# A change to a kernel

A Trainium2 kernel in raw Bass. Each change is traced through the code before it is run; then its result is given, and at the end why.

## The inputs

From the reference program:

~~~python
D_MODEL = 2048
BATCH = 1
SEQ = 256
DEPTH = 1
CHUNK = 64
MEM_LEN = 256
Q_BLOCK = 128
TOKEN_BLOCK = 128
EPS = 1e-6
ROPE_THETA = 10000.0
A_WIDTH = D_MODEL // 2
A_HEADS = 8
A_HEAD_DIM = A_WIDTH // A_HEADS
IDX_HEADS = 16
IDX_DIM = 64
TOP_K_MAX = 256
POOL_WIDTH = D_MODEL // 4
POOL_WINDOWS = (2, 4, 8, 16)
POOL_GROUP = POOL_WIDTH // 4
M_WIDTH = D_MODEL // 4
M_HEADS = 4
M_HEAD_DIM = M_WIDTH // M_HEADS
IN_SPLITS = (A_WIDTH, A_WIDTH, A_WIDTH, IDX_HEADS * IDX_DIM, IDX_DIM, IDX_HEADS, POOL_WIDTH, M_WIDTH)
IN_WIDTH = 3 * A_WIDTH + IDX_HEADS * IDX_DIM + IDX_DIM + IDX_HEADS + POOL_WIDTH + M_WIDTH
MIX_WIDTH = A_WIDTH + POOL_WIDTH + M_WIDTH
PEER_HEADS = 8
N_KEYS = 128
N_EXPERTS = N_KEYS * N_KEYS
PEER_TOPK = 16
PEER_KEY_DIM = 256
kernel_name = 'hybrid_dsa_pool_mem_peer_block'
_drawn_inputs = setup_inputs
def setup_inputs(seed: int = 0) -> dict:
    key = jax.random.key(seed)
    ks = jax.random.split(key, 20)
    f32 = jnp.float32
    def nrm(k, shape, scale):
        return jax.random.normal(k, shape, f32) * scale
    def gain(k, shape):
        return 1.0 + 0.02 * jax.random.normal(k, shape, f32)
    L = DEPTH
    return {
        'x': jax.random.normal(ks[0], (BATCH, SEQ, D_MODEL), f32),
        'mem': jax.random.normal(ks[1], (BATCH, MEM_LEN, D_MODEL), f32),
        'attn_norm_gain': gain(ks[2], (L, D_MODEL)),
        'w_in': nrm(ks[3], (L, D_MODEL, IN_WIDTH), D_MODEL ** -0.5),
        'q_norm_gain': gain(ks[4], (L, A_HEAD_DIM)),
        'k_norm_gain': gain(ks[5], (L, A_HEAD_DIM)),
        'pool_w': nrm(ks[6], (L, len(POOL_WINDOWS), POOL_GROUP, POOL_GROUP), POOL_GROUP ** -0.5),
        'pool_scale': gain(ks[7], (L, POOL_WIDTH)),
        'mem_norm_gain': gain(ks[8], (L, D_MODEL)),
        'w_mem_kv': nrm(ks[9], (L, D_MODEL, 2 * M_WIDTH), D_MODEL ** -0.5),
        'mq_norm_gain': gain(ks[10], (L, M_HEAD_DIM)),
        'mk_norm_gain': gain(ks[11], (L, M_HEAD_DIM)),
        'w_out': nrm(ks[12], (L, MIX_WIDTH, D_MODEL), MIX_WIDTH ** -0.5),
        'ffn_norm_gain': gain(ks[13], (L, D_MODEL)),
        'peer_w_q': nrm(ks[14], (L, D_MODEL, PEER_HEADS * PEER_KEY_DIM), D_MODEL ** -0.5),
        'peer_sub_keys_1': nrm(ks[15], (L, N_KEYS, PEER_KEY_DIM // 2), (PEER_KEY_DIM // 2) ** -0.5),
        'peer_sub_keys_2': nrm(ks[16], (L, N_KEYS, PEER_KEY_DIM // 2), (PEER_KEY_DIM // 2) ** -0.5),
        'peer_u': nrm(ks[17], (L, N_EXPERTS, D_MODEL), D_MODEL ** -0.5),
        'peer_v': nrm(ks[18], (L, N_EXPERTS, D_MODEL), 0.5),
    }
def setup_inputs(seed=0):
    import zlib
    import numpy as np
    out = dict(_drawn_inputs(seed))
    spreads = {}
    factors = {'q_norm_gain': 14.053,
     'k_norm_gain': 11.666,
     'mem_norm_gain': 6.411,
     'mq_norm_gain': 6.713,
     'mk_norm_gain': 7.367,
     'pool_scale': 8.0,
     'ffn_norm_gain': 5.012}
    for name, (base, spread) in spreads.items():
        noise = np.random.default_rng([zlib.crc32(name.encode()), seed]).standard_normal(out[name].shape)
        drawn = base * np.exp(spread * noise) if base else spread * noise
        out[name] = jnp.asarray(drawn.astype(out[name].dtype))
    for name, factor in factors.items():
        out[name] = (out[name] * factor).astype(out[name].dtype)
    return out
~~~

## The kernel

This version passes the check below. Parts that the changes do not touch are left out, as marked.

~~~python
from contextlib import ExitStack
import concourse.bass as bass
from concourse import mybir
import numpy as np
F32 = mybir.dt.float32
F32R = mybir.dt.float32r
U32 = mybir.dt.uint32
ALU = mybir.AluOpType
ACT = mybir.ActivationFunctionType
AX_X = mybir.AxisListType.X
P = 128
D = 2048
S = 256
TB = S // P
KT = D // P
EPS = 1e-6
A_HEADS, M_HEADS, IDX_HEADS = 8, 4, 16
UNIT = 2048
C = 512
CHUNKS = [("km", 0, 0, C), ("vm", 0, 512, C),
          ("qm", 1, 4688, C), ("qi", 1, 3072, C), ("qi", 1, 3584, C), ("ki", 1, 4096, 80), ("q", 1, 0, C),
          ("k", 1, 1024, C), ("q", 1, 512, C), ("k", 1, 1536, C), ("v", 1, 2048, C), ("v", 1, 2560, C),
          ("pu", 1, 4176, C)]
NC = len(CHUNKS)
UNITS_OF = [4 if ch[3] == C else 1 for ch in CHUNKS]
FIRST_OF = [sum(UNITS_OF[:c]) for c in range(NC + 1)]
CHUNK_OF = [c for c in range(NC) for _ in range(UNITS_OF[c])]
N_X = FIRST_OF[2]
N_KI = FIRST_OF[5]
N_OUT = FIRST_OF[-1]
N_WQ = N_OUT + 16
N_EXP = N_WQ + 16
QTR = 32
QUARTERS = P // QTR
N_ALL = N_EXP + 2 * QUARTERS * QTR
NORMED = [c for c in range(NC) if CHUNKS[c][0] in ("q", "k", "qm", "km")]
TR_CHUNKS = [c for c in range(NC) if CHUNKS[c][0] in ("qi", "ki", "q", "k", "qm", "km")]
TR_STEPS = sorted((FIRST_OF[c + 1] + 2 + part, c, part) for c in TR_CHUNKS for part in range(2)
                  if not (CHUNKS[c][0] == "ki" and part == 0))
TR_AT = {slot: t for t, (slot, _, _) in enumerate(TR_STEPS)}
TR_DONE = {(c, part): t + 1 for t, (_, c, part) in enumerate(TR_STEPS)}
IDX_AT = {26 + g: g for g in range(8)}
TOP_AT = (35, 36, 37, 38)
HEAD_SLOTS = [16 + i for i in range(M_HEADS)] + [39 + i for i in range(A_HEADS)]
HEADS = len(HEAD_SLOTS)
LOGIT_AT = {x: i for i, x in enumerate(HEAD_SLOTS)}
PROBT_AT = {x + 1: i for i, x in enumerate(HEAD_SLOTS)}
AV_AT = {x + 2: i for i, x in enumerate(HEAD_SLOTS)}
XSQ_SLOT = 2
PEER_HEADS, PEER_K = 8, 16
SLOTS = PEER_HEADS * PEER_K
GT = 8
GROUPS = S // GT
EXP_TILE = 10
SLOT_TILE = 15
ROUTE = 16
PAIR_AT = (7, 11)
ADD_ORDER = (1, 0, 2, 3, 4, 5, 6, 7)
NOT_ADMISSIBLE = -1e38
TAKEN = -3e38
ATT_SCALE = 128.0 ** -0.5
IDX_SCALE = 64.0 ** -0.5
def u_first(q):
    return N_EXP + 2 * QTR * q
def v_first(q):
    return u_first(q) + QTR
def pool_share(n):
    return 1536 if N_OUT + 2 <= n < N_EXP + ROUTE + 2 else 1024
def build(nc, a, out):
    with ExitStack() as ctx:
        def sb(name, shape, dt=F32):
            return ctx.enter_context(nc.sbuf_tensor(name, shape, dt))
        def sem(name):
            return ctx.enter_context(nc.semaphore(name))
        resid = sb("resid", [P, TB, D])
        big = sb("big", [P, 2 * QTR * S])
        XT = sb("XT", [P, KT, 2, S], F32R)
        raw = sb("raw", [P, 2, UNIT])
        hi = sb("hi", [P, 2, UNIT], F32R)
        lo = sb("lo", [P, 2, UNIT], F32R)
# ... lines 81 to 126 left out
        def mixed_of(i):
            return qmT[:, i, :] if i < M_HEADS else qT[:, i - M_HEADS, :]
# ... lines 129 to 135 left out
        i1T, i2T = scr[:, 2048:2304], scr[:, 2304:2560]
        gT = scr[:, 2560:3072].rearrange("p (n t) -> p n t", n=2)
# ... lines 138 to 148 left out
        bank = [ctx.enter_context(nc.psum_tensor(f"bank{i}", [P, 512], F32)) for i in range(8)]
# ... lines 150 to 158 left out
        pe_used = sem("pe_used")
# ... lines 160 to 188 left out
        comb_done = sem("comb_done")
# ... lines 190 to 195 left out
        slots_psum = sem("slots_psum")
        slots_evac = sem("slots_evac")
        gsplit_done = sem("gsplit_done")
# ... lines 199 to 203 left out
        prod_done = sem("prod_done")
        ah_done = sem("ah_done")
        al_done = sem("al_done")
        v_added = sem("v_added")
        out_done = sem("out_done")
        dve_step = sem("dve_step")
        block = ctx.enter_context(nc.Block())
        def xt_before(r):
            return KT * r
        @block.sync
        def _(sp):
            def load_unit(n, slot, src):
                if not (isinstance(n, int) and n < 2):
                    sp.wait_ge(hi_done, n - 1)
                    sp.wait_ge(lo_dve_done, n - 1)
                    sp.wait_ge(lo_pool_done, n - 1)
                sp.dma_start(raw[:, slot, 0:src.shape[-1]], src).then_inc(raw_in[slot], 16)
# ... lines 221 to 238 left out
                    for s in range(2):
                        load_unit(i * 2 + (n0 + s), (n0 + s) % 2,
                                  a["v"][:, bass.ds(i * 2 + (q * QTR + s), 1), :].rearrange("p o f -> p (o f)"))
            for i, x in enumerate(ADD_ORDER):
                b, c = x // 4, x % 4
                sp.wait_ge(v_added, 8 * (QUARTERS - 1) + i + 1)
                sp.dma_start(out[b * P:(b + 1) * P, c * C:(c + 1) * C], resid[:, b, c * C:(c + 1) * C])\
                    .then_inc(out_done, 16)
            sp.wait_ge(out_done, 16 * 4 * TB)
        @block.gpsimd
        def _(pool):
            def lo_pool(n, slot, share):
                pool.wait_ge(hi_done, n + 1)
                if not (isinstance(n, int) and n < 2):
                    pool.wait_ge(pe_used, n - 1)
                nc.gpsimd.tensor_tensor(lo[:, slot, 0:share], raw[:, slot, 0:share], hi[:, slot, 0:share].bitcast(F32),
                                        ALU.subtract).then_inc(lo_pool_done, 1)
            def lo_pool_range(first, end):
                with pool.Fori(0, (end - first) // 2) as i:
                    for s in range(2):
                        lo_pool(i * 2 + (first + s), (first + s) % 2, pool_share(first))
            def weigh(g_abs, t0, s):
                pool.wait_ge(oh2_eq, g_abs + 1)
                o = oh2[:, s, :, :, :]
                nc.gpsimd.tensor_tensor(o, o, gT[:, :, bass.ds(t0, GT)].rearrange("p n t -> p t n").unsqueeze(3)
                                        .to_broadcast([P, GT, 2, QTR]), ALU.mult).then_inc(oh2_done, 1)
            lo_pool(0, 0, pool_share(0))
            lo_pool(1, 1, pool_share(1))
            lo_pool_range(2, 10)
            pool.wait_ge(xt_psum, 8)
            pool.dma_start(poolM, a["c_pool"]).then_inc(poolm_in, 16)
            lo_pool_range(10, N_OUT + 1)
            lo_pool(N_OUT + 1, (N_OUT + 1) % 2, pool_share(N_OUT + 1))
            lo_pool_range(N_OUT + 2, N_EXP + ROUTE + 2)
            pool.wait_ge(gsplit_done, 1)
            for s in range(2):
                weigh(s, s * GT, s)
            with pool.Fori(0, (QTR - ROUTE) // 2 - 1) as i:
                for s in range(2):
                    n = N_EXP + ROUTE + 2 + s
                    lo_pool(i * 2 + n, n % 2, pool_share(n))
                    for r in range(2):
                        weigh(i * 4 + (2 * s + r + 2), i * (4 * GT) + (2 * s + r + 2) * GT, r)
            for s in range(2):
                n = N_EXP + QTR + s
                lo_pool(n, n % 2, pool_share(n))
                if s == 0:
                    for g in range(GROUPS - 2, GROUPS):
                        weigh(g, g * GT, g % 2)
            for q in range(QUARTERS):
                if q >= 1:
                    for s in range(2):
                        weigh(q * GROUPS + s, s * GT, s)
                    n0 = u_first(q) + 2
                    with pool.Fori(0, QTR // 2 - 1) as i:
                        for s in range(2):
                            lo_pool(i * 2 + (n0 + s), (n0 + s) % 2, pool_share(n0))
                            weigh(i * 2 + (q * GROUPS + s + 2), i * (2 * GT) + (s + 2) * GT, s)
                    for s in range(2):
                        n = n0 + QTR - 2 + s
                        lo_pool(n, n % 2, pool_share(n))
                n0 = v_first(q) + 2
                lo_pool_range(n0, n0 + QTR if q < QUARTERS - 1 else N_ALL)
        @block.scalar
        def _(act):
            def make_hi(n):
                act.wait_ge(raw_in[n % 2], 16 * (n // 2 + 1))
                if n >= 2:
                    act.wait_ge(pe_used, n - 1)
                nc.scalar.activation(hi[:, n % 2, :], raw[:, n % 2, :], ACT.Copy).then_inc(hi_done, 1)
            def make_hi_loop(i, n0):
                act.wait_ge(raw_in[n0 % 2], i * 16 + 16 * (n0 // 2 + 1))
                act.wait_ge(pe_used, i * 2 + (n0 - 1))
                nc.scalar.activation(hi[:, n0 % 2, :], raw[:, n0 % 2, :], ACT.Copy).then_inc(hi_done, 1)
            def square(src, junk, b, o):
                return nc.scalar.activation(junk, src, ACT.Square, accum_out=ssq[:, b, o:o + 1])
            def row_std(r):
                act.wait_ge(var_done, r + 1)
                nc.scalar.activation(rstd[:, r, :], var, ACT.Sqrt).then_inc(std_done, 1)
            def xt_high(psum_round, xt_round, gain):
                for k in range(KT):
                    act.wait_ge(xt_psum, 8 * psum_round + k // 2 + 1)
                    src = bank[4 + k // 2 % 4][:, (k % 2) * S:(k % 2 + 1) * S]
                    nc.scalar.activation(XT[:, k, 0, :], src, ACT.Copy, scale=gains[:, gain, k:k + 1]).then_inc(xt_hi, 1)
# ... lines 323 to 337 left out
            def head_std(c):
                act.wait_ge(hvar_done, NORMED.index(c) + 1)
                nc.scalar.activation(hstat[:, 2, :], hstat[:, 1, :], ACT.Sqrt).then_inc(hstd_done, 1)
# ... lines 341 to 351 left out
            def index_relu(g):
                act.wait_ge(idx_psum, g + 1)
                if g >= 1:
                    act.wait_ge(idx_added, g)
                for h in range(2):
                    ins = nc.scalar.activation(relu[:, h, :, :], bank[6 + h][:, :].rearrange("p (j s) -> p j s", j=2),
                                               ACT.Relu, scale=IDX_SCALE)
                ins.then_inc(idx_relu, 1)
            def exponentials(i):
                act.wait_ge(logit_masked, i + 1)
                for b in range(TB):
                    ins = nc.scalar.activation(prob[:, i % 2, b, :], prob[:, i % 2, b, :], ACT.Exp,
                                               bias=astat[:, i % 2, 0, b:b + 1], accum_out=astat[:, i % 2, 1, b:b + 1])
                ins.then_inc(prob_exp, 1)
            def evac_probT(i):
                act.wait_ge(probT_psum, i + 1)
                if i >= 2:
                    act.wait_ge(av_psum, i - 1)
                nc.scalar.activation(probT[:, i % 2, :, :], bank[7][:, :].rearrange("p (b s) -> p b s", b=TB),
                                     ACT.Copy).then_inc(probT_evac, 1)
            def evac_av(i):
                act.wait_ge(av_psum, i + 1)
                nc.scalar.activation(mixed_of(i), bank[5][:, 0:S], ACT.Copy).then_inc(av_evac, 1)
# ... lines 375 to 436 left out
            def load_gelu_table(i):
                nc.scalar.activation(table_junk[:, i:i + 1], ident[:, 0:1], ACT.Gelu)
            def gelu(i, j0, q):
                act.wait_ge(comb_done, i * 2 + (16 + q * QTR + j0 + 1))
                nc.scalar.activation(acts[:, bass.ds(i * 2 + j0, 1), :], comb[:, (u_first(q) + j0) % 2, :].unsqueeze(1), ACT.Gelu)\
                    .then_inc(gelu_done, 1)
            for q in range(QUARTERS):
                n0 = u_first(q)
                if q == 0:
                    load_gelu_table(0)
                    for first, end in ((0, EXP_TILE), (EXP_TILE, SLOT_TILE // 2 * 2)):
                        with act.Fori(0, (end - first) // 2) as i:
                            for s in range(2):
                                make_hi_loop(i, n0 + first + s + 2)
                                gelu(i, first + s, 0)
                        if end == EXP_TILE:
                            act.wait_ge(pick_shift, 1)
                            nc.scalar.activation(pick, pick, ACT.Exp).then_inc(pick_exp, 1)
                            load_gelu_table(1)
                    for j in range(SLOT_TILE // 2 * 2, ROUTE):
                        if j == SLOT_TILE:
                            for x, dst in enumerate((i1T, i2T)):
                                act.wait_ge(slots_psum, x + 1)
                                nc.scalar.activation(dst, bank[4 + x][:, 0:S], ACT.Copy).then_inc(slots_evac, 1)
                        make_hi(n0 + j + 2)
                        gelu(0, j, 0)
                    with act.Fori(0, (QTR - ROUTE) // 2) as i:
                        for s in range(2):
                            make_hi_loop(i, n0 + ROUTE + s + 2)
                            gelu(i, ROUTE + s, 0)
                else:
                    with act.Fori(0, QTR // 2) as i:
                        for s in range(2):
                            make_hi_loop(i, n0 + s + 2)
                            gelu(i, s, q)
                n0 = v_first(q)
                for s in range(2):
                    act.wait_ge(prod_done, q * QTR + s + 1)
                    nc.scalar.activation(ah[:, s, :], prod[:, s, :], ACT.Copy).then_inc(ah_done, 1)
                with act.Fori(0, QTR // 2 - 1) as i:
                    for s in range(2):
                        make_hi_loop(i, n0 + s + 2)
                        act.wait_ge(prod_done, i * 2 + (q * QTR + s + 3))
                        nc.scalar.activation(ah[:, s, :], prod[:, s, :], ACT.Copy).then_inc(ah_done, 1)
                if q < QUARTERS - 1:
                    for s in range(2):
                        make_hi(n0 + QTR + s)
        @block.vector
        def _(dve):
            steps = [0]
            def step(ins):
                steps[0] += 1
                ins.then_inc(dve_step, 1)
            def steps_but(k):
                dve.wait_ge(dve_step, steps[0] - k)
            def link(ins):
                step(ins)
                steps_but(0)
            tt = nc.vector.tensor_tensor
            def lo_dve(n, slot, share):
                dve.wait_ge(hi_done, n + 1)
                if not (isinstance(n, int) and n < 2):
                    dve.wait_ge(pe_used, n - 1)
                tt(lo[:, slot, share:UNIT], raw[:, slot, share:UNIT], hi[:, slot, share:UNIT].bitcast(F32),
                   ALU.subtract).then_inc(lo_dve_done, 1)
            def row_rstd(r):
                dve.wait_ge(ssq_done, r + 1)
                sums = ssq[:, :, 0]
                if r == 2:
                    link(nc.vector.tensor_reduce(ssum, ssq, AX_X, ALU.add))
                    sums = ssum
                nc.vector.tensor_scalar(var, sums, 1.0 / D, EPS, ALU.mult, ALU.add).then_inc(var_done, 1)
                dve.wait_ge(std_done, r + 1)
                nc.vector.reciprocal(rstd[:, r, :], rstd[:, r, :]).then_inc(rstd_done, 1)
                dve.wait_ge(rstd_done, r + 1)
            def xt_low(xt_round, gain):
                for k in range(KT):
                    dve.wait_ge(xt_hi, xt_before(xt_round) + (k | 1) + 1)
                    src = bank[4 + k // 2 % 4][:, (k % 2) * S:(k % 2 + 1) * S]
                    nc.vector.scalar_tensor_tensor(XT[:, k, 1, :], src, gains[:, gain, k:k + 1],
                                                   XT[:, k, 0, :].bitcast(F32), ALU.mult, ALU.subtract).then_inc(xt_lo, 1)
            def heads_a(c):
                z = zt[:, c % 2].rearrange("p b (h d) -> p (b h) d", d=P)
                t = tmpA.rearrange("p (h d) -> p h d", d=P)
                dve.wait_ge(z_evac, c + 1)
                link(tt(t, z, z, ALU.mult))
                link(nc.vector.tensor_reduce(hstat[:, 0, :], t, AX_X, ALU.add))
                nc.vector.tensor_scalar(hstat[:, 1, :], hstat[:, 0, :], 1.0 / P, EPS, ALU.mult, ALU.add)\
                    .then_inc(hvar_done, 1)
            def signal_ready(ins, c):
                ins.then_inc(z_ready, 1)
                dve.wait_ge(z_ready, TR_CHUNKS.index(c) + 1)
# ... lines 529 to 575 left out
            def take_eight(b):
                link(nc.vector.max(top8, score[:, b, :]))
                link(nc.vector.match_replace(score[:, b, :], top8, score[:, b, :], TAKEN))
# ... lines 579 to 658 left out
            def add_halves(b):
                nc.vector.tensor_reduce(comb[:, b, :], bank[b][:, :].rearrange("p (n t) -> p t n", n=2), AX_X, ALU.add)\
                    .then_inc(comb_done, 1)
            def combine_query(m):
                if m >= 2:
                    dve.wait_ge(key_psum, m - 1)
                dve.wait_ge(pe_used, N_WQ + m + 1)
                add_halves((N_WQ + m) % 2)
            def combine_tile(j, q, b):
                if not (isinstance(j, int) and q == 0 and j < 2):
                    dve.wait_ge(gelu_done, j + (q * QTR - 1))
                dve.wait_ge(pe_used, j + (u_first(q) + 1))
                add_halves(b)
            def key_list(m, b):
                return keysc[:, m % 2, b, :], v16[:, b, m, :], ix16[:, b, m, :]
            def pair_list(b, h):
                step(tt(cand[:, b, :].rearrange("p (a c) -> p a c", a=16),
                        v16[:, b, 2 * h, :].unsqueeze(2).to_broadcast([P, 16, 16]),
                        v16[:, b, 2 * h + 1, :].unsqueeze(1).to_broadcast([P, 16, 16]), ALU.add))
                return cand[:, b, :], pick[:, b, h, :], ci[:, b, 16 * h:16 * h + 16]
# ... lines 679 to 696 left out
            def positions():
                nc.vector.tensor_copy(ixf, ix16)
                pairs = ci.rearrange("p b (h k) -> p (b h) k", h=8)
                halves = cab.rearrange("p b (h w) k -> p (b h) w k", w=2)
                nc.vector.tensor_single_scalar(halves[:, :, 0, :], pairs, 4, ALU.logical_shift_right)
                link(nc.vector.tensor_single_scalar(halves[:, :, 1, :], pairs, 15, ALU.bitwise_and))
                link(nc.vector.tensor_copy(abf, cab))
            def entries(b, first, end):
                for a in range(first, end):
                    ins = nc.vector.scalar_tensor_tensor(
                        sel[:, a, :, :], abf[:, b, :, :], float(a),
                        ixf[:, b, :, a].unsqueeze(2).to_broadcast([P, 16, 16]), ALU.is_equal, ALU.mult)
                link(ins)
            def picked(b, which):
                nc.vector.tensor_reduce(isel[:, which, b, :].rearrange("p (h k) -> p h k", h=8),
                                        sel.rearrange("p a (h w) k -> p w h k a", w=2)[:, which], AX_X, ALU.add).then_inc(slots_picked, 1)
                dve.wait_ge(slots_picked, 2 * b + which + 1)
            def take_weights(g_abs, t0, s):
                dve.wait_ge(g_psum, g_abs + 1)
                nc.vector.tensor_reduce(gts[:, bass.ds(t0 * QTR, GT * QTR)].rearrange("p (t j) -> p t j", j=QTR),
                                        bank[2 + s][:, :].rearrange("p (t n j) -> p t j n", t=GT, n=2), AX_X, ALU.add)\
                    .then_inc(g_evac, 1)
            def one_hots(t0, s, q):
                tt(oh2[:, s, :, :, :], iota[:, q * QTR:(q + 1) * QTR].unsqueeze(1).unsqueeze(1).to_broadcast([P, GT, 2, QTR]),
                   i2T[:, bass.ds(t0, GT)].unsqueeze(2).unsqueeze(3).to_broadcast([P, GT, 2, QTR]),
                   ALU.is_equal).then_inc(oh2_eq, 1)
                tt(oh1[:, s, :, :], iota.unsqueeze(1).to_broadcast([P, GT, P]),
                   i1T[:, bass.ds(t0, GT)].unsqueeze(2).to_broadcast([P, GT, P]), ALU.is_equal).then_inc(oh1_done, 1)
            for j in range(ROUTE):
# ... lines 726 to 753 left out
                    link(tt(pick, pick, gsum.unsqueeze(3).to_broadcast([P, TB, 8, 16]), ALU.mult))
                if j == 13:
                    picked(1, 1)
                if j == SLOT_TILE:
                    dve.wait_ge(slots_psum, 3)
                    link(nc.vector.tensor_copy(gT[:, 0, :].bitcast(F32R), bank[6][:, 0:S]))
                    tt(gT[:, 1, :], bank[6][:, 0:S], gT[:, 0, :], ALU.subtract).then_inc(gsplit_done, 1)
                    dve.wait_ge(slots_evac, 2)
                    for s in range(2):
                        one_hots(s * GT, s, 0)
            with dve.Fori(0, (QTR - ROUTE) // 2 - 1) as i:
                for s in range(2):
                    n = N_EXP + ROUTE + s
                    combine_tile(i * 2 + (ROUTE + s), 0, n % 2)
                    lo_dve(i * 2 + (n + 2), n % 2, pool_share(n + 2))
                    for r in range(2):
                        take_weights(i * 4 + (2 * s + r), i * (4 * GT) + (2 * s + r) * GT, r)
                        one_hots(i * (4 * GT) + (2 * s + r + 2) * GT, r, 0)
            for s in range(2):
                n = N_EXP + QTR - 2 + s
                combine_tile(QTR - 2 + s, 0, n % 2)
                lo_dve(n + 2, n % 2, pool_share(n + 2))
                for r in range(2):
                    g = GROUPS - 4 + 2 * s + r
                    take_weights(g, g * GT, r)
                    if s == 0:
                        one_hots((g + 2) * GT, r, 0)
            for q in range(QUARTERS):
                if q >= 1:
                    for s in range(2):
                        one_hots(s * GT, s, q)
                    n0 = u_first(q)
                    with dve.Fori(0, QTR // 2 - 1) as i:
                        for s in range(2):
                            combine_tile(i * 2 + s, q, (n0 + s) % 2)
                            lo_dve(i * 2 + (n0 + s + 2), (n0 + s) % 2, pool_share(n0))
                            take_weights(i * 2 + (q * GROUPS + s), i * (2 * GT) + s * GT, s)
                            one_hots(i * (2 * GT) + (s + 2) * GT, s, q)
                    for s in range(2):
                        n = n0 + QTR - 2 + s
                        combine_tile(QTR - 2 + s, q, n % 2)
                        lo_dve(n + 2, n % 2, pool_share(n0))
                        g = GROUPS - 2 + s
                        take_weights(q * GROUPS + g, g * GT, s)
                def weighted(j, s):
                    if not isinstance(j, int):
                        j = bass.ds(j, 1)
                        x, g = acts[:, j, :].rearrange("p o t -> p (o t)"), gts_tj[:, :, j].rearrange("p t o -> p (t o)")
                    else:
                        x, g = acts[:, j, :], gts_tj[:, :, j]
                    tt(prod[:, s, :], x, g, ALU.mult).then_inc(prod_done, 1)
                def weighted_low(count, s):
                    dve.wait_ge(ah_done, count)
                    tt(al[:, s, :], prod[:, s, :], ah[:, s, :].bitcast(F32), ALU.subtract).then_inc(al_done, 1)
                dve.wait_ge(g_evac, (q + 1) * GROUPS)
                dve.wait_ge(gelu_done, q * QTR + 2)
                for s in range(2):
                    weighted(s, s)
                for s in range(2):
                    weighted_low(q * QTR + s + 1, s)
                dve.wait_ge(gelu_done, (q + 1) * QTR)
                n0 = v_first(q)
                with dve.Fori(0, QTR // 2 - 1) as i:
                    for s in range(2):
                        dve.wait_ge(al_done, i * 2 + (q * QTR + s + 1))
# ... lines 819 to 822 left out
                    for s in range(2):
                        n = n0 + QTR + s
                        lo_dve(n, n % 2, pool_share(n))
                dve.wait_ge(pe_used, n0 + QTR)
                for x in ADD_ORDER:
                    r = resid[:, x // 4, (x % 4) * C:(x % 4 + 1) * C]
                    tt(r, r, bank[x][:, :], ALU.add).then_inc(v_added, 1)
        @block.tensor
        def _(pe):
            def unit_there(n):
                pe.wait_ge(hi_done, n + 1)
                pe.wait_ge(lo_dve_done, n + 1)
                pe.wait_ge(lo_pool_done, n + 1)
# ... lines 836 to 902 left out
            def transpose_probs(i):
                pe.wait_ge(prob_ready, i + 1)
                if i >= 1:
                    pe.wait_ge(probT_evac, i)
                for k in range(TB):
                    for b in range(TB):
                        ins = nc.tensor.transpose(bank[7][:, k * S + b * P:k * S + (b + 1) * P],
                                                  prob[:, i % 2, b, k * P:(k + 1) * P], ident)
                ins.then_inc(probT_psum, 1)
            def times_v(i):
                pe.wait_ge(probT_evac, i + 1)
                if i >= 1:
                    pe.wait_ge(av_evac, i)
                h = i - M_HEADS
                pe.wait_ge(z_evac, 2 if i < M_HEADS else 11 if h < 4 else 12)
                for k in range(TB):
                    vv = vm_sb[:, k, i * P:(i + 1) * P] if h < 0 else v_sb[:, k, h * P:(h + 1) * P]
                    ins = nc.tensor.matmul(bank[5][:, 0:S], vv, probT[:, i % 2, k, :], start=(k == 0), stop=(k == TB - 1))
                ins.then_inc(av_psum, 1)
# ... lines 922 to 998 left out
            def tile(j, q, n0):
                unit_there(j + u_first(q))
                pe.wait_ge(comb_done, j + (16 + q * QTR - 1))
                expert_products(n0 % 2, n0 % 2)
            def group(g_abs, s):
                pe.wait_ge(oh1_done, g_abs + 1)
                pe.wait_ge(oh2_done, g_abs + 1)
                if not (isinstance(g_abs, int) and g_abs < 2):
                    pe.wait_ge(g_evac, g_abs - 1)
                for t in range(GT):
                    ins = nc.tensor.matmul(bank[2 + s][:, 2 * t * QTR:2 * (t + 1) * QTR], oh1[:, s, t, :],
                                           oh2[:, s, t, :, :].rearrange("p n j -> p (n j)"), start=True, stop=True)
                ins.then_inc(g_psum, 1)
            def v_products(n, slot, s, first, last):
                unit_there(n)
                for b in range(TB):
                    xh, xl = ah[:, s, b * P:(b + 1) * P], al[:, s, b * P:(b + 1) * P]
                    for c in range(4):
                        vh, vl = hi[:, slot, c * C:(c + 1) * C], lo[:, slot, c * C:(c + 1) * C]
                        o = bank[4 * b + c][:, :]
                        nc.tensor.matmul(o, xh, vh, start=first, stop=False, skip_group_check=True)
                        nc.tensor.matmul(o, xh, vl, start=False, stop=False, skip_group_check=True)
                        ins = nc.tensor.matmul(o, xl, vh, start=False, stop=last, skip_group_check=True)
                ins.then_inc(pe_used, 1)
            for q in range(QUARTERS):
                n0 = u_first(q)
                if q == 0:
                    with pe.Fori(0, SLOT_TILE // 2) as i:
                        for s in range(2):
                            tile(i * 2 + s, 0, n0 + s)
                    for j in range(SLOT_TILE // 2 * 2, SLOT_TILE):
                        tile(j, 0, n0 + j)
                    pe.wait_ge(slots_picked, 4)
                    pe.wait_ge(key_evac, 16)
                    for x in range(3):
                        for b in range(TB):
                            src = isel[:, x, b, :] if x < 2 else pick[:, b, :, :].rearrange("p h k -> p (h k)")
                            ins = nc.tensor.transpose(bank[4 + x][:, b * P:(b + 1) * P], src, ident)
                        ins.then_inc(slots_psum, 1)
                    for j in range(SLOT_TILE, ROUTE + 1):
                        tile(j, 0, n0 + j)
                    for r in range(2):
                        group(r, r)
                    tile(ROUTE + 1, 0, n0 + ROUTE + 1)
                    for r in range(2):
                        group(2 + r, r)
                    with pe.Fori(1, (QTR - ROUTE) // 2) as i:
                        for s in range(2):
                            tile(i * 2 + (ROUTE + s), 0, n0 + ROUTE + s)
                            for r in range(2):
                                group(i * 4 + (2 * s + r), r)
                else:
                    for s in range(2):
                        pe.wait_ge(v_added, 8 * (q - 1) + s + 1)
                        tile(s, q, n0 + s)
                        pe.wait_ge(v_added, 8 * (q - 1) + s + 3)
                        group(q * GROUPS + s, s)
                    with pe.Fori(1, QTR // 2) as i:
                        for s in range(2):
                            tile(i * 2 + s, q, n0 + s)
                            group(i * 2 + (q * GROUPS + s), s)
                    pe.wait_ge(v_added, 8 * q)
                pe.wait_ge(comb_done, 16 + (q + 1) * QTR)
                pe.wait_ge(g_evac, (q + 1) * GROUPS)
                n0 = v_first(q)
                for s in range(2):
                    pe.wait_ge(al_done, q * QTR + s + 1)
                    v_products(n0 + s, (n0 + s) % 2, s, s == 0, False)
                with pe.Fori(1, QTR // 2 - 1) as i:
                    for s in range(2):
                        pe.wait_ge(al_done, i * 2 + (q * QTR + s + 1))
                        v_products(i * 2 + (n0 + s), (n0 + s) % 2, s, False, False)
                for s in range(2):
                    pe.wait_ge(al_done, (q + 1) * QTR - 1 + s)
                    n = n0 + QTR - 2 + s
                    v_products(n, n % 2, s, False, s == 1)
def constants():
    pos = np.arange(S, dtype=np.float32)
    def rope(half):
        inv = (np.float32(10000.0) ** (-np.arange(half, dtype=np.float32) / np.float32(half))).astype(np.float32)
        ang = (pos[:, None] * inv[None, :]).astype(np.float32)
        t = np.stack([np.cos(ang), np.sin(ang)]).astype(np.float32)
        return np.ascontiguousarray(t.reshape(2, TB, P, half).transpose(2, 0, 1, 3))
    main = np.zeros((P, 256), np.float32)
    main[:, 0:128] = np.eye(P)
    main[:, 128:256] = np.arange(P)[None, :]
    chunk = np.arange(S) // 64
    adm = np.where(chunk[None, :] <= chunk[:, None], 0.0, NOT_ADMISSIBLE).astype(np.float32)
    adm = np.ascontiguousarray(adm.reshape(TB, P, S).transpose(1, 0, 2))
    pool = np.zeros((4, S, S), np.float32)
    for g, w in enumerate((2, 4, 8, 16)):
        for t in range(S):
            lo_ = max(t + 1 - w, 0)
            pool[g, lo_:t + 1, t] = np.float32(1.0) / np.float32(t + 1 - lo_)
            pool[g, t, t] -= 1.0
    pool = np.ascontiguousarray(pool.reshape(4, TB, P, S).transpose(2, 0, 1, 3))
    return main, adm, pool, rope(64).reshape(P, -1), rope(32).reshape(P, -1)
def units(w, width):
    n = w.shape[1] // width
    k = UNIT // width
    t = w.reshape(KT // k, k, P, n, width)
    return t.transpose(3, 0, 2, 1, 4).reshape(n * (KT // k), P, k * width)
def kernel(**inputs):
# ... lines 1102 to 1126 left out
    aps = {n: nc.dram_tensor(f"in_{n}", v.shape, F32, kind="ExternalInput").ap() for n, v in arrays.items()}
    out = nc.dram_tensor("out_h", (S, D), F32, kind="ExternalOutput").ap()
# ... lines 1129 to 1132 left out
~~~

## The check

Each version is built for the chip and then run in the instruction-level simulator with its race detector on. The run must end, and the outputs must be finite and agree with the reference within bounds. A version can fail by a data race, a semaphore race, a deadlock, NaN or inf, wrong values, a read of memory that it has not written, or a refusal by the build. The simulator fills memory that was never written with NaN and refuses most reads of bytes that still belong to an earlier tile.

## Change 1, to the kernel above

~~~diff
--- before.py
+++ after.py
@@ -52,10 +52,9 @@
 GT = 8
 GROUPS = S // GT
 EXP_TILE = 10
-SLOT_TILE = 15
-ROUTE = 16
+ROUTE = 15
 PAIR_AT = (7, 11)
-ADD_ORDER = (1, 0, 2, 3, 4, 5, 6, 7)
+V_BANKS = (1, 2, 3, 0, 5, 6, 7, 4)
 NOT_ADMISSIBLE = -1e38
 TAKEN = -3e38
 ATT_SCALE = 128.0 ** -0.5
@@ -65,7 +64,7 @@
 def v_first(q):
     return u_first(q) + QTR
 def pool_share(n):
-    return 1536 if N_OUT + 2 <= n < N_EXP + ROUTE + 2 else 1024
+    return 1536 if N_OUT + 2 <= n < N_EXP + QTR + 2 else 1024
 def build(nc, a, out):
     with ExitStack() as ctx:
         def sb(name, shape, dt=F32):
@@ -204,6 +203,7 @@
         prod_done = sem("prod_done")
         ah_done = sem("ah_done")
         al_done = sem("al_done")
+        v_psum = sem("v_psum")
         v_added = sem("v_added")
         out_done = sem("out_done")
         dve_step = sem("dve_step")
@@ -239,7 +239,7 @@
                     for s in range(2):
                         load_unit(i * 2 + (n0 + s), (n0 + s) % 2,
                                   a["v"][:, bass.ds(i * 2 + (q * QTR + s), 1), :].rearrange("p o f -> p (o f)"))
-            for i, x in enumerate(ADD_ORDER):
+            for i, x in enumerate(V_BANKS):
                 b, c = x // 4, x % 4
                 sp.wait_ge(v_added, 8 * (QUARTERS - 1) + i + 1)
                 sp.dma_start(out[b * P:(b + 1) * P, c * C:(c + 1) * C], resid[:, b, c * C:(c + 1) * C])\
@@ -269,34 +269,41 @@
             pool.dma_start(poolM, a["c_pool"]).then_inc(poolm_in, 16)
             lo_pool_range(10, N_OUT + 1)
             lo_pool(N_OUT + 1, (N_OUT + 1) % 2, pool_share(N_OUT + 1))
-            lo_pool_range(N_OUT + 2, N_EXP + ROUTE + 2)
+            lo_pool_range(N_OUT + 2, N_EXP + ROUTE + 1)
+            lo_pool(N_EXP + ROUTE + 1, (N_EXP + ROUTE + 1) % 2, pool_share(N_EXP + ROUTE + 1))
             pool.wait_ge(gsplit_done, 1)
             for s in range(2):
                 weigh(s, s * GT, s)
-            with pool.Fori(0, (QTR - ROUTE) // 2 - 1) as i:
+            with pool.Fori(0, (QTR - 1 - ROUTE) // 2 - 1) as i:
                 for s in range(2):
                     n = N_EXP + ROUTE + 2 + s
                     lo_pool(i * 2 + n, n % 2, pool_share(n))
                     for r in range(2):
                         weigh(i * 4 + (2 * s + r + 2), i * (4 * GT) + (2 * s + r + 2) * GT, r)
-            for s in range(2):
-                n = N_EXP + QTR + s
+            for s in range(3):
+                n = N_EXP + QTR - 1 + s
                 lo_pool(n, n % 2, pool_share(n))
                 if s == 0:
                     for g in range(GROUPS - 2, GROUPS):
                         weigh(g, g * GT, g % 2)
             for q in range(QUARTERS):
                 if q >= 1:
-                    for s in range(2):
-                        weigh(q * GROUPS + s, s * GT, s)
                     n0 = u_first(q) + 2
-                    with pool.Fori(0, QTR // 2 - 1) as i:
+                    for j in range(2):
+                        lo_pool(n0 + j, (n0 + j) % 2, pool_share(n0))
+                        for g in ((2,), (3, 4))[j]:
+                            weigh(q * GROUPS + g, g * GT, g % 2)
+                    with pool.Fori(1, QTR // 2 - 2) as i:
                         for s in range(2):
                             lo_pool(i * 2 + (n0 + s), (n0 + s) % 2, pool_share(n0))
-                            weigh(i * 2 + (q * GROUPS + s + 2), i * (2 * GT) + (s + 2) * GT, s)
+                            weigh(i * 2 + (q * GROUPS + s + 3), i * (2 * GT) + (s + 3) * GT, (s + 3) % 2)
+                    for j in range(QTR - 4, QTR):
+                        lo_pool(n0 + j, (n0 + j) % 2, pool_share(n0))
+                        if j == QTR - 4:
+                            weigh((q + 1) * GROUPS - 1, S - GT, 1)
+                if q < QUARTERS - 1:
                     for s in range(2):
-                        n = n0 + QTR - 2 + s
-                        lo_pool(n, n % 2, pool_share(n))
+                        weigh((q + 1) * GROUPS + s, s * GT, s)
                 n0 = v_first(q) + 2
                 lo_pool_range(n0, n0 + QTR if q < QUARTERS - 1 else N_ALL)
         @block.scalar
@@ -444,7 +451,7 @@
                 n0 = u_first(q)
                 if q == 0:
                     load_gelu_table(0)
-                    for first, end in ((0, EXP_TILE), (EXP_TILE, SLOT_TILE // 2 * 2)):
+                    for first, end in ((0, EXP_TILE), (EXP_TILE, ROUTE - 1)):
                         with act.Fori(0, (end - first) // 2) as i:
                             for s in range(2):
                                 make_hi_loop(i, n0 + first + s + 2)
@@ -453,26 +460,28 @@
                             act.wait_ge(pick_shift, 1)
                             nc.scalar.activation(pick, pick, ACT.Exp).then_inc(pick_exp, 1)
                             load_gelu_table(1)
-                    for j in range(SLOT_TILE // 2 * 2, ROUTE):
-                        if j == SLOT_TILE:
-                            for x, dst in enumerate((i1T, i2T)):
-                                act.wait_ge(slots_psum, x + 1)
-                                nc.scalar.activation(dst, bank[4 + x][:, 0:S], ACT.Copy).then_inc(slots_evac, 1)
-                        make_hi(n0 + j + 2)
-                        gelu(0, j, 0)
-                    with act.Fori(0, (QTR - ROUTE) // 2) as i:
+                    make_hi(n0 + ROUTE + 1)
+                    gelu(0, ROUTE - 1, 0)
+                    for x, dst in enumerate((i1T, i2T)):
+                        act.wait_ge(slots_psum, x + 1)
+                        nc.scalar.activation(dst, bank[4 + x][:, 0:S], ACT.Copy).then_inc(slots_evac, 1)
+                    with act.Fori(0, (QTR - 1 - ROUTE) // 2) as i:
                         for s in range(2):
                             make_hi_loop(i, n0 + ROUTE + s + 2)
                             gelu(i, ROUTE + s, 0)
                 else:
-                    with act.Fori(0, QTR // 2) as i:
+                    with act.Fori(0, QTR // 2 - 1) as i:
                         for s in range(2):
                             make_hi_loop(i, n0 + s + 2)
                             gelu(i, s, q)
-                n0 = v_first(q)
+                    make_hi(n0 + QTR)
+                    gelu(0, QTR - 2, q)
                 for s in range(2):
                     act.wait_ge(prod_done, q * QTR + s + 1)
                     nc.scalar.activation(ah[:, s, :], prod[:, s, :], ACT.Copy).then_inc(ah_done, 1)
+                make_hi(n0 + QTR + 1)
+                gelu(0, QTR - 1, q)
+                n0 = v_first(q)
                 with act.Fori(0, QTR // 2 - 1) as i:
                     for s in range(2):
                         make_hi_loop(i, n0 + s + 2)
@@ -754,14 +763,13 @@
                     link(tt(pick, pick, gsum.unsqueeze(3).to_broadcast([P, TB, 8, 16]), ALU.mult))
                 if j == 13:
                     picked(1, 1)
-                if j == SLOT_TILE:
-                    dve.wait_ge(slots_psum, 3)
-                    link(nc.vector.tensor_copy(gT[:, 0, :].bitcast(F32R), bank[6][:, 0:S]))
-                    tt(gT[:, 1, :], bank[6][:, 0:S], gT[:, 0, :], ALU.subtract).then_inc(gsplit_done, 1)
-                    dve.wait_ge(slots_evac, 2)
-                    for s in range(2):
-                        one_hots(s * GT, s, 0)
-            with dve.Fori(0, (QTR - ROUTE) // 2 - 1) as i:
+            dve.wait_ge(slots_psum, 3)
+            link(nc.vector.tensor_copy(gT[:, 0, :].bitcast(F32R), bank[6][:, 0:S]))
+            tt(gT[:, 1, :], bank[6][:, 0:S], gT[:, 0, :], ALU.subtract).then_inc(gsplit_done, 1)
+            dve.wait_ge(slots_evac, 2)
+            for s in range(2):
+                one_hots(s * GT, s, 0)
+            with dve.Fori(0, (QTR - 1 - ROUTE) // 2 - 1) as i:
                 for s in range(2):
                     n = N_EXP + ROUTE + s
                     combine_tile(i * 2 + (ROUTE + s), 0, n % 2)
@@ -770,8 +778,8 @@
                         take_weights(i * 4 + (2 * s + r), i * (4 * GT) + (2 * s + r) * GT, r)
                         one_hots(i * (4 * GT) + (2 * s + r + 2) * GT, r, 0)
             for s in range(2):
-                n = N_EXP + QTR - 2 + s
-                combine_tile(QTR - 2 + s, 0, n % 2)
+                n = N_EXP + QTR - 3 + s
+                combine_tile(QTR - 3 + s, 0, n % 2)
                 lo_dve(n + 2, n % 2, pool_share(n + 2))
                 for r in range(2):
                     g = GROUPS - 4 + 2 * s + r
@@ -780,21 +788,26 @@
                         one_hots((g + 2) * GT, r, 0)
             for q in range(QUARTERS):
                 if q >= 1:
-                    for s in range(2):
-                        one_hots(s * GT, s, q)
                     n0 = u_first(q)
-                    with dve.Fori(0, QTR // 2 - 1) as i:
+                    for j in range(2):
+                        combine_tile(j, q, (n0 + j) % 2)
+                        lo_dve(n0 + j + 2, (n0 + j) % 2, pool_share(n0))
+                        for g in ((0,), (1, 2))[j]:
+                            take_weights(q * GROUPS + g, g * GT, g % 2)
+                            one_hots((g + 2) * GT, g % 2, q)
+                    with dve.Fori(1, QTR // 2 - 2) as i:
                         for s in range(2):
                             combine_tile(i * 2 + s, q, (n0 + s) % 2)
                             lo_dve(i * 2 + (n0 + s + 2), (n0 + s) % 2, pool_share(n0))
-                            take_weights(i * 2 + (q * GROUPS + s), i * (2 * GT) + s * GT, s)
-                            one_hots(i * (2 * GT) + (s + 2) * GT, s, q)
-                    for s in range(2):
-                        n = n0 + QTR - 2 + s
-                        combine_tile(QTR - 2 + s, q, n % 2)
-                        lo_dve(n + 2, n % 2, pool_share(n0))
-                        g = GROUPS - 2 + s
-                        take_weights(q * GROUPS + g, g * GT, s)
+                            take_weights(i * 2 + (q * GROUPS + s + 1), i * (2 * GT) + (s + 1) * GT, (s + 1) % 2)
+                            one_hots(i * (2 * GT) + (s + 3) * GT, (s + 1) % 2, q)
+                    for j in range(QTR - 4, QTR - 1):
+                        combine_tile(j, q, (n0 + j) % 2)
+                        lo_dve(n0 + j + 2, (n0 + j) % 2, pool_share(n0))
+                        g = j + 1
+                        take_weights(q * GROUPS + g, g * GT, g % 2)
+                        if j == QTR - 4:
+                            one_hots((g + 2) * GT, g % 2, q)
                 def weighted(j, s):
                     if not isinstance(j, int):
                         j = bass.ds(j, 1)
@@ -811,8 +824,13 @@
                     weighted(s, s)
                 for s in range(2):
                     weighted_low(q * QTR + s + 1, s)
+                n0 = v_first(q)
+                combine_tile(QTR - 1, q, (n0 - 1) % 2)
+                lo_dve(n0 + 1, (n0 + 1) % 2, pool_share(n0 + 1))
+                if q < QUARTERS - 1:
+                    for s in range(2):
+                        one_hots(s * GT, s, q + 1)
                 dve.wait_ge(gelu_done, (q + 1) * QTR)
-                n0 = v_first(q)
                 with dve.Fori(0, QTR // 2 - 1) as i:
                     for s in range(2):
                         dve.wait_ge(al_done, i * 2 + (q * QTR + s + 1))
@@ -823,8 +841,11 @@
                     for s in range(2):
                         n = n0 + QTR + s
                         lo_dve(n, n % 2, pool_share(n))
-                dve.wait_ge(pe_used, n0 + QTR)
-                for x in ADD_ORDER:
+                for i, x in enumerate(V_BANKS):
+                    if i < 7:
+                        dve.wait_ge(v_psum, 7 * q + i + 1)
+                    else:
+                        dve.wait_ge(pe_used, n0 + QTR)
                     r = resid[:, x // 4, (x % 4) * C:(x % 4 + 1) * C]
                     tt(r, r, bank[x][:, :], ALU.add).then_inc(v_added, 1)
         @block.tensor
@@ -1009,25 +1030,28 @@
                     ins = nc.tensor.matmul(bank[2 + s][:, 2 * t * QTR:2 * (t + 1) * QTR], oh1[:, s, t, :],
                                            oh2[:, s, t, :, :].rearrange("p n j -> p (n j)"), start=True, stop=True)
                 ins.then_inc(g_psum, 1)
-            def v_products(n, slot, s, first, last):
+            def v_products(n, slot, s, first=False, last=False, unit_of_q=None):
                 unit_there(n)
-                for b in range(TB):
+                for x in V_BANKS:
+                    b, c = x // 4, x % 4
+                    if unit_of_q is not None and x == 0:
+                        pe.wait_ge(comb_done, 16 + (unit_of_q + 1) * QTR)
                     xh, xl = ah[:, s, b * P:(b + 1) * P], al[:, s, b * P:(b + 1) * P]
-                    for c in range(4):
-                        vh, vl = hi[:, slot, c * C:(c + 1) * C], lo[:, slot, c * C:(c + 1) * C]
-                        o = bank[4 * b + c][:, :]
-                        nc.tensor.matmul(o, xh, vh, start=first, stop=False, skip_group_check=True)
-                        nc.tensor.matmul(o, xh, vl, start=False, stop=False, skip_group_check=True)
-                        ins = nc.tensor.matmul(o, xl, vh, start=False, stop=last, skip_group_check=True)
+                    vh, vl = hi[:, slot, c * C:(c + 1) * C], lo[:, slot, c * C:(c + 1) * C]
+                    o = bank[x][:, :]
+                    nc.tensor.matmul(o, xh, vh, start=first, stop=False, skip_group_check=True)
+                    nc.tensor.matmul(o, xh, vl, start=False, stop=False, skip_group_check=True)
+                    ins = nc.tensor.matmul(o, xl, vh, start=False, stop=last, skip_group_check=True)
+                    if last and x != V_BANKS[-1]:
+                        ins.then_inc(v_psum, 1)
                 ins.then_inc(pe_used, 1)
             for q in range(QUARTERS):
                 n0 = u_first(q)
                 if q == 0:
-                    with pe.Fori(0, SLOT_TILE // 2) as i:
+                    with pe.Fori(0, ROUTE // 2) as i:
                         for s in range(2):
                             tile(i * 2 + s, 0, n0 + s)
-                    for j in range(SLOT_TILE // 2 * 2, SLOT_TILE):
-                        tile(j, 0, n0 + j)
+                    tile(ROUTE - 1, 0, n0 + ROUTE - 1)
                     pe.wait_ge(slots_picked, 4)
                     pe.wait_ge(key_evac, 16)
                     for x in range(3):
@@ -1035,43 +1059,45 @@
                             src = isel[:, x, b, :] if x < 2 else pick[:, b, :, :].rearrange("p h k -> p (h k)")
                             ins = nc.tensor.transpose(bank[4 + x][:, b * P:(b + 1) * P], src, ident)
                         ins.then_inc(slots_psum, 1)
-                    for j in range(SLOT_TILE, ROUTE + 1):
-                        tile(j, 0, n0 + j)
-                    for r in range(2):
-                        group(r, r)
-                    tile(ROUTE + 1, 0, n0 + ROUTE + 1)
-                    for r in range(2):
-                        group(2 + r, r)
-                    with pe.Fori(1, (QTR - ROUTE) // 2) as i:
+                    for s in range(2):
+                        tile(ROUTE + s, 0, n0 + ROUTE + s)
+                        for r in range(2):
+                            group(2 * s + r, r)
+                    with pe.Fori(1, (QTR - 1 - ROUTE) // 2) as i:
                         for s in range(2):
                             tile(i * 2 + (ROUTE + s), 0, n0 + ROUTE + s)
                             for r in range(2):
                                 group(i * 4 + (2 * s + r), r)
                 else:
-                    for s in range(2):
-                        pe.wait_ge(v_added, 8 * (q - 1) + s + 1)
-                        tile(s, q, n0 + s)
-                        pe.wait_ge(v_added, 8 * (q - 1) + s + 3)
-                        group(q * GROUPS + s, s)
-                    with pe.Fori(1, QTR // 2) as i:
+                    pe.wait_ge(v_added, 8 * (q - 1) + 1)
+                    tile(0, q, n0)
+                    pe.wait_ge(v_added, 8 * (q - 1) + 2)
+                    group(q * GROUPS, 0)
+                    pe.wait_ge(v_added, 8 * (q - 1) + 4)
+                    tile(1, q, n0 + 1)
+                    for g in (1, 2):
+                        group(q * GROUPS + g, g % 2)
+                    with pe.Fori(1, QTR // 2 - 1) as i:
                         for s in range(2):
                             tile(i * 2 + s, q, n0 + s)
-                            group(i * 2 + (q * GROUPS + s), s)
+                            group(i * 2 + (q * GROUPS + s + 1), (s + 1) % 2)
+                    tile(QTR - 2, q, n0 + QTR - 2)
+                    group((q + 1) * GROUPS - 1, 1)
                     pe.wait_ge(v_added, 8 * q)
-                pe.wait_ge(comb_done, 16 + (q + 1) * QTR)
+                tile(QTR - 1, q, n0 + QTR - 1)
                 pe.wait_ge(g_evac, (q + 1) * GROUPS)
                 n0 = v_first(q)
                 for s in range(2):
                     pe.wait_ge(al_done, q * QTR + s + 1)
-                    v_products(n0 + s, (n0 + s) % 2, s, s == 0, False)
+                    v_products(n0 + s, (n0 + s) % 2, s, first=s == 0, unit_of_q=q if s == 0 else None)
                 with pe.Fori(1, QTR // 2 - 1) as i:
                     for s in range(2):
                         pe.wait_ge(al_done, i * 2 + (q * QTR + s + 1))
-                        v_products(i * 2 + (n0 + s), (n0 + s) % 2, s, False, False)
+                        v_products(i * 2 + (n0 + s), (n0 + s) % 2, s)
                 for s in range(2):
                     pe.wait_ge(al_done, (q + 1) * QTR - 1 + s)
                     n = n0 + QTR - 2 + s
-                    v_products(n, n % 2, s, False, s == 1)
+                    v_products(n, n % 2, s, last=s == 1)
 def constants():
     pos = np.arange(S, dtype=np.float32)
     def rope(half):
~~~

### Trace

1. Hunks in order.
   - Constants: `SLOT_TILE` goes, `ROUTE` 16→15, `ADD_ORDER` becomes `V_BANKS = (1,2,3,0,5,6,7,4)`, and the `pool_share` upper bound moves to `N_EXP+QTR+2`.
   - Semaphore `v_psum` is added. The SP output order follows `V_BANKS`.
   - Pool: `lo_pool`/`weigh` are re-cut, and groups 0 and 1 of quarter q+1 are weighed before the V units of q.
   - ACT: slot evacuation stays after gelu 14; gelu 31 and the hi of V unit 1 move after the first two `ah`.
   - DVE: groups are shifted by one, `combine_tile(QTR-1)` moves after `weighted_low`, and the adds wait on `v_psum`.
   - PE: `v_products` walks `V_BANKS`, the `comb_done` wait moves inside it, and the groups are re-cut.

2. Numbers. Twelve chunks of 4 units plus one give N_OUT = 49, so N_WQ = 65 and N_EXP = 81. `u_first(q)` = 81+64q is odd, so even tiles use bank 1 and odd tiles bank 0. Tile 30 is in bank 1 and tile 31 in bank 0.

3. Are all hi units made once? Offsets from `u_first`:
   - q=0: the loops make 2..11 and 12..15, then `make_hi(n0+ROUTE+1)` makes 16. Eight trips from `n0+ROUTE+s+2` make 17..32, and `make_hi(n0+QTR+1)` makes 33.
   - q≥1: 15 trips make 2..31, then 32 and 33.
   - The gelus match: 15..30 and 31 for q=0; 0..29, 30 and 31 afterwards. The counts close.

4. Low parts for q=0.
   - Pool: `lo_pool_range(51, 97)` is 46 units, an even count, ending at offset 15. Then come 16, seven trips for 17..30, and `range(3)` for 31, 32, 33.
   - DVE: seven trips give lo 17..30 with combines 15..28. The tail gives combines 29, 30 and lo 31, 32. `lo_dve(n0 + 1)` gives 33.
   - Shares: 17..33 are 1536 on both sides, since the bound is offset 34. The Pool's V range starts at 34 with 1024.
   - The DVE's V loop body is partly left out, so its share argument is not visible. To cover every column it must evaluate to 1024; this is left unjudged.

5. Low parts for q≥1. Pool makes 2, 3, then 4..29 (i=1..13), then 30..33. DVE makes 2, 3, 4..29, then 30, 31, 32, then 33. The share is 1024 throughout. Both sides cover every unit.

6. Groups for q≥1.
   - DVE takes 0; 1, 2; 3..28 by `i * 2 + (q * GROUPS + s + 1)`; then 29, 30, 31. One-hots are 2; 3, 4; 5..30; 31. Groups 0 and 1 were built at the end of the previous quarter.
   - Pool weighs 2; 3, 4; 5..30; 31, in the same order.
   - PE runs 0; 1, 2; 3..30; 31. Slots are g%2 everywhere; `(s + 1) % 2` agrees for odd shifts.
   - For q=0, PE runs 0..3, then 4..31 for i=1..7. DVE takes 0..27 then 28..31. The sequence numbers match.

7. Can early one-hots for q+1 overwrite operands in use? They follow `take_weights` of groups 30 and 31, which waited `g_psum`, so the matmuls reading both slots have finished. The pool's in-place weighing follows `oh2_eq`. No overlap remains.

8. Is there a cycle around tile 31?
   - PE's `tile(31)` needs hi 31 (ACT, before its `ah`), lo 31 (DVE, before `weighted`; Pool) and `comb_done` 46+32q, which is tile 29. None of these needs tile 31.
   - DVE `weighted` needs gelus 0 and 1 and all `g_evac`, its own earlier increments. ACT then writes `ah`, and DVE writes `al`.
   - DVE `combine_tile(31)` needs `pe_used` for tile 31. ACT `make_hi(33)` needs `pe_used` = n0+32, also tile 31. Pool lo 33 needs that hi.
   - PE's first V unit is offset 32, whose hi and lo precede all of this. It can enter bank 1 and stop at bank 0 until the combine. No edge returns.

9. First trips for q≥1. PE tile 0, g0, tile 1, g1, g2. Weigh 2 follows lo u+2, which needs only tile 0; one-hot 2 follows combine 0 and take 0. Weighs 3 and 4 follow lo u+3, needing tile 1; one-hot 4 needs take 2, and g2's matmul needs only weigh 2. Middle trip i=1: lo u+4 needs tile 2, and weigh 5 needs take 3, whose group follows tile 2 with weigh 3 done. Last: weigh 31 follows lo u+30 and take 29; g31 follows tile 30. Progress holds.

10. The moved `comb_done` wait: who protects bank 1 against the first V matmul? The printed wait no longer covers tile 30 before bank 1. But `gelu(0, QTR - 2, q)` (or the loop's last trip for q=0) waits for combine 30. The strict-FIFO ACT then makes `ah`, DVE waits `ah_done`, and PE waits `al_done`. That closes it.
   - Bank 0 has `comb_done` 16+(q+1)·32 directly.
   - Banks 2 and 3 have `g_evac`.
   - For q=0, banks 4, 5 and 6 were read before `slots_evac` and the one-hots. For q≥1, `v_added` 8q precedes.

11. Adds against PE. In the last unit each of the first seven banks increments `v_psum` on its third matmul, seven per quarter; DVE waits 7q+i+1, and bank 4 waits `pe_used`. The Trainium skill on PSUM forbids two engines in one bank and quadrant; here the bank being added is finished and PE is in another. The increments sit on the matmuls themselves, which complete in program order.

12. Reuse after the adds. Tile 0 (bank 1) waits add 1; group 0 (bank 2) waits add 2; tile 1 (bank 0) and group 1 (bank 3) wait add 4, which covers 3 and 0. All agree with `V_BANKS`. SP waits 24+i+1 in the same order.
   - Before the adds, `lo_dve(n0+33)` waits for the whole last V unit when q<3. That only delays them, since PE does not wait for an add inside that unit.

13. `comb`, `acts` and `lo` reuse.
   - Combine 31 writes `comb[0]` after gelu 29 (`gelu_done` 30+32q).
   - Gelu 31 is awaited by `gelu_done` (q+1)·32 before the V loop's weights.
   - lo 33 waits `pe_used` of tile 31.

14. Slot routing. The transposes still follow tile 14 and `slots_picked` 4; ACT evacuates after gelu 14, and DVE splits before combine 15. The left-out body of `for j in range(ROUTE)` is now one trip shorter, and the old j=15 work shown is moved out. `expert_products` is left out as well.

15. Weighing. No printed line yields a race, a cycle or an uncovered slice. The riskiest new access is the first V matmul into bank 1 and then bank 0 while tile 31 is still being combined. It is closed by the ACT chain and by `pe.wait_ge(comb_done, 16 + (unit_of_q + 1) * QTR)`. The residual risk is the unseen share in the V loop. The forecast is a pass.

Verdict before the run: it passes the check (chance of passing: 82 in 100).

### Result

The version passed the check.

## Why change 1 passed

A near version deadlocked:

~~~text
DeadlockException: Deadlock detected!
simulate(): machine quiescent with 48 timeline(s) still parked — deadlock:
  core 0 I-4849: parked on SemWait { wait: SyncWait { sync_type: semaphore, id: 161, ant_name: Some("v_psum"), wait_mode: sem_ge_imm, wait_value: Some(22), wait_reg: None }, receive_overhead_ns: 7 }
  core 0 I-639: parked on SemWait { wait: SyncWait { sync_type: semaphore, id: 162, ant_name: Some("v_added"), wait_mode: sem_ge_imm, wait_value: Some(25), wait_reg: None }, receive_overhead_ns: 0 }
[cut]
~~~

From that version to this one:

~~~diff
--- before.py
+++ after.py
@@ -270,5 +270,6 @@
             lo_pool_range(10, N_OUT + 1)
             lo_pool(N_OUT + 1, (N_OUT + 1) % 2, pool_share(N_OUT + 1))
-            lo_pool_range(N_OUT + 2, N_EXP + ROUTE + 2)
+            lo_pool_range(N_OUT + 2, N_EXP + ROUTE + 1)
+            lo_pool(N_EXP + ROUTE + 1, (N_EXP + ROUTE + 1) % 2, pool_share(N_EXP + ROUTE + 1))
             pool.wait_ge(gsplit_done, 1)
             for s in range(2):
~~~

The riskiest place is the Pool's low-part count. `lo_pool_range` runs `(end - first) // 2` trips of two units, so an odd range loses its last unit without an error; the code itself sets that rule. With `ROUTE = 15`, N_OUT+2 is 51 and N_EXP+ROUTE+2 is 98.

The near version's call therefore spans 47 units, makes 51..96 and drops unit 97. `lo_pool_done` stays one short from there on. The next unit's increment can still satisfy each wait `lo_pool_done, n + 1`, so PE can go on: unit 97 runs without its own Pool low part, and each later wait passes only once the Pool has made unit n + 1. Unit 336, the last of N_ALL = 337, has no successor, so its wait for 337 never passes.

The message fits: `v_psum` 22 is 7·3+1, the first add of quarter 3, and `v_added` 25 is 8·3+1, SP's first output wait. Both follow from the last `v_products` never running; the message does not print PE's own wait.

This version ends the range at 97, an even 46 units, and adds `lo_pool(N_EXP + ROUTE + 1, ...)` for unit 97. The count after unit n is again n + 1.

The early entry into V is held too: gelu 30 stands before the first `ah` on ACT, and bank 0 waits for `comb_done` 16+(q+1)·32.

The trace in hindsight. Step 4 decided it: `lo_pool_range(51, 97)` is 46 units ending at offset 15, then offset 16 comes alone, which is exactly the line the near version lacks. The trace did not name the odd 47-unit trap as a risk; its closing step put the first V matmul into bank 1 first, and that access is indeed closed as step 10 says.

Steps 4, 12 and 14 leaned on left-out lines: the share in DVE's V loop, the `q<3` condition around the last `lo_dve` calls, and the `range(ROUTE)` body with `expert_products`. The pass shows only that these lines failed no check in the simulator run; on a chip they are not run.

To carry over. When a change shifts the bound of a loop that halves its range with `//`, check that the count is still even and that the semaphore total still reaches the last unit's wait; one missing increment may park only the final consumer.
